# A change to a kernel

A Trainium2 kernel in raw Bass. Each change is traced through the code before it is run; then its result is given, and at the end why.

## The inputs

From the reference program:

~~~python
D_MODEL = 1024
BATCH = 1
SEQ = 512
DEPTH = 2
GRID_W = 64
Q_BLOCK = 128
HEAD_DIM = 64
EPS = 1e-6
A_HEADS = 8
A_KV_HEADS = 2
A_GROUP = A_HEADS // A_KV_HEADS
A_WIDTH = A_HEADS * HEAD_DIM
A_KV_WIDTH = A_KV_HEADS * HEAD_DIM
ROPE_THETA = 10000.0
B_WIDTH = D_MODEL // 2
B_GROUPS = 8
CONV_WIDTH = 31
EVEN_IN = A_WIDTH + 2 * A_KV_WIDTH + 2 * B_WIDTH
EVEN_MIX = A_WIDTH + B_WIDTH
C_HEADS = 8
C_HEAD_DIM = D_MODEL // (2 * C_HEADS)
C_WIDTH = 2 * C_HEADS * C_HEAD_DIM
ODD_IN = 3 * C_WIDTH
REL_BUCKETS = 32
REL_MAX_DIST = 128
MOE_GROUPS = 4
MOE_PER_GROUP = 8
MOE_EXPERTS = MOE_GROUPS * MOE_PER_GROUP
MOE_TOPK = 2
MOE_HIDDEN = 512
MOE_BLOCK = 128
N_EVEN = (DEPTH + 1) // 2
N_ODD = DEPTH // 2
kernel_name = 'hybrid_gqa_conformer_diffattn_hmoe_encoder'
_drawn_inputs = setup_inputs
def setup_inputs(seed: int = 0) -> dict:
    key = jax.random.key(seed)
    ks = jax.random.split(key, 32)
    f32 = jnp.float32
    def nrm(k, shape, scale):
        return jax.random.normal(k, shape, f32) * scale
    def gain(k, shape):
        return 1.0 + 0.02 * jax.random.normal(k, shape, f32)
    D = D_MODEL
    return {
        'x': jax.random.normal(ks[0], (BATCH, SEQ, D), f32),
        'norm_mix': gain(ks[1], (DEPTH, D)),
        'norm_ffn': gain(ks[2], (DEPTH, D)),
        'norm_final': gain(ks[3], (D,)),
        'ev_w_in': nrm(ks[4], (N_EVEN, D, EVEN_IN), D ** -0.5),
        'ev_q_norm': gain(ks[5], (N_EVEN, HEAD_DIM)),
        'ev_k_norm': gain(ks[6], (N_EVEN, HEAD_DIM)),
        'ev_conv_w': nrm(ks[7], (N_EVEN, CONV_WIDTH, B_WIDTH), CONV_WIDTH ** -0.5),
        'ev_conv_b': nrm(ks[8], (N_EVEN, B_WIDTH), 0.02),
        'ev_gn_g': gain(ks[9], (N_EVEN, B_WIDTH)),
        'ev_gn_b': nrm(ks[10], (N_EVEN, B_WIDTH), 0.02),
        'ev_w_out': nrm(ks[11], (N_EVEN, EVEN_MIX, D), EVEN_MIX ** -0.5),
        'od_w_in': nrm(ks[12], (N_ODD, D, ODD_IN), D ** -0.5),
        'od_lam_q1': nrm(ks[13], (N_ODD, C_HEAD_DIM), 0.1),
        'od_lam_k1': nrm(ks[14], (N_ODD, C_HEAD_DIM), 0.1),
        'od_lam_q2': nrm(ks[15], (N_ODD, C_HEAD_DIM), 0.1),
        'od_lam_k2': nrm(ks[16], (N_ODD, C_HEAD_DIM), 0.1),
        'od_subln': gain(ks[17], (N_ODD, 2 * C_HEAD_DIM)),
        'od_w_out': nrm(ks[18], (N_ODD, C_WIDTH, D), C_WIDTH ** -0.5),
        'rel_bias': nrm(ks[19], (REL_BUCKETS, C_HEADS), 0.5),
        'moe_w_group': nrm(ks[20], (DEPTH, D, MOE_GROUPS), D ** -0.5),
        'moe_b_group': nrm(ks[21], (DEPTH, MOE_GROUPS), 0.01),
        'moe_w_expert': nrm(ks[22], (DEPTH, D, MOE_EXPERTS), D ** -0.5),
        'moe_b_expert': nrm(ks[23], (DEPTH, MOE_EXPERTS), 0.01),
        'moe_w1': nrm(ks[24], (DEPTH, MOE_EXPERTS, D, MOE_HIDDEN), D ** -0.5),
        'moe_w3': nrm(ks[25], (DEPTH, MOE_EXPERTS, D, MOE_HIDDEN), D ** -0.5),
        'moe_w2': nrm(ks[26], (DEPTH, MOE_EXPERTS, MOE_HIDDEN, D), MOE_HIDDEN ** -0.5),
    }
def setup_inputs(seed=0):
    import zlib
    import numpy as np
    out = dict(_drawn_inputs(seed))
    spreads = {}
    factors = {'norm_final': 9.07,
     'ev_q_norm': 5.047,
     'ev_k_norm': 4.614,
     'moe_b_group': 15.189,
     'od_subln': 3.725,
     'moe_b_expert': 2.721}
    for name, (base, spread) in spreads.items():
        noise = np.random.default_rng([zlib.crc32(name.encode()), seed]).standard_normal(out[name].shape)
        drawn = base * np.exp(spread * noise) if base else spread * noise
        out[name] = __import__('jax').numpy.asarray(drawn.astype(out[name].dtype))
    for name, factor in factors.items():
        out[name] = (out[name] * factor).astype(out[name].dtype)
    return out
~~~

## The kernel

This version passes the check below. Parts that the changes do not touch are left out, as marked.

~~~python
import math
P = 128
T, D = 512, 1024
TT, KD = T // P, D // P
DEPTH = 2
HD = 64
A_HEADS, A_KV = 8, 2
A_HEADS_PER_KV = A_HEADS // A_KV
CONV_W = 31
C_HEADS = 8
NG, NPG, NE = 4, 8, 32
FH = 512
FK = FH // P
HH = FH // 2
SLOT = 64
NBLK = NE + 2 * T // SLOT
RING = 3
LAM_INIT = 0.8 - 0.6 * math.exp(-0.3 * 1)
NB_L0, NB_L1 = 6, 8
REL = 1024
RB_W = T + 3 * P
# ... lines 22 to 28 stand in the diff
C_W = _at
P_COLS = {}
_at = 0
# ... lines 32 to 37 left out
def build(nc, x, consts, params, bucket, norm_final, ev_w_in, ev_w_out, od_w_in, od_w_out, w1, w3, w2, out):
# ... lines 39 to 42 left out
    I32, U32 = mybir.dt.int32, mybir.dt.uint32
    ALU, ACT, AX = mybir.AluOpType, mybir.ActivationFunctionType, mybir.AxisListType.X
    ctx = ExitStack()
    with ctx:
        base = (nc.sbuf_base + 127) // 128 * 128
        size_of = {F32: 4, F32R: 4, BF16: 2, I32: 4, U32: 4}
        class Region:
            def __init__(self, at, size):
                self.at, self.end = at, at + size
            def take(self, name, shape, dt=F32):
                n = size_of[dt]
                for s in shape[1:]:
                    n *= s
                n = (n + 31) // 32 * 32
                t = nc.alloc_sbuf_tensor_at(name, shape, dt, offset=self.at)
                self.at += n
                assert self.at <= self.end, name
                return t
        KB = 1024
# ... lines 62 to 66 left out
        ring_at = rows_at + 16 * KB
        tail_at = ring_at + 144 * KB
        tail_size = nc.sbuf_usable_end - tail_at
        X = keep.take("X", [P, TT, D])
        CT = keep.take("CT", [P, C_W])
# ... lines 72 to 75 left out
        def cst(name):
            a, w = C_COLS[name]
            return CT[:, a:a + w]
# ... lines 79 to 82 left out
        HN = rows.take("HN", [P, TT, D])
        PT = Region(rows_at, 16 * KB).take("PT", [P, 2, TT, T])
# ... lines 85 to 87 left out
        xg = xg2[0:SLOT, :]
        xT = mw.take("xT", [P, KD, SLOT])
        hh2 = mw.take("hh2", [P, FH])
        hh = hh2[0:SLOT, :]
        sgate = mw.take("sgate", [P, FH])
        hT = mw.take("hT", [P, FK, SLOT])
        ysb = mw.take("ysb", [P, 512])
        ring = Region(ring_at, 144 * KB)
        W13, W2 = [], []
        for s in range(RING):
# ... lines 98 to 104 stand in the diff
        raw0 = m0.take("raw0", [P, 2, 4, 512])
        whi0, wlo0 = m0.take("whi0", [P, 4, 512], F32R), m0.take("wlo0", [P, 4, 512], F32R)
        zqk = m0.take("zqk", [P, TT, 640])
# ... lines 108 to 111 left out
        ctmp = Region(ring_at + 96 * KB, 8 * KB).take("ctmp", [P, 4, T])
        qT0 = m0.take("qT0", [P, 4, T])
        zeros = m0.take("zeros", [P, T])
# ... lines 115 to 126 left out
        tl = Region(tail_at, tail_size)
        bkt = tl.take("bkt", [32, REL])
        line = tl.take("line", [8, REL])
        tl = Region(tail_at, tail_size)
        P0 = tl.take("P0", [P, 3, T])
        tl = Region(tail_at, tail_size)
        Am = tl.take("Am", [P, 2, T])
        osq = tl.take("osq", [P, T])
        msum = tl.take("msum", [P, 2, T])
# ... lines 136 to 141 stand in the diff
        ssum = sm.take("ssum", [P, 64])
        rsum = sm.take("rsum", [P, 64])
        ssq = sm.take("ssq", [P, 40])
        gc = sm.take("gc", [P, 2, TT, HD])
        gs = sm.take("gs", [P, 2, TT, HD])
        sm = Region(small_at, 8 * KB)
# ... lines 148 to 151 left out
        gi = sm.take("gi", [P, TT, 8], U32)
        em = sm.take("em", [P, TT, 8])
        ei = sm.take("ei", [P, TT, 8], U32)
        r4 = sm.take("r4", [P, 12, TT])
        ohg = sm.take("ohg", [P, TT, NG])
        elw = sm.take("elw", [P, TT, NG, NPG])
        elg = sm.take("elg", [P, TT, NPG])
# ... lines 159 to 182 stand in the diff
        s_const, s_bkt, s_gfin = sem("s_const"), sem("s_bkt"), sem("s_gfin")
        s_x = [sem(f"s_x_{t}") for t in range(TT)]
        s_line_mm, s_line, s_line_st = sem("s_line_mm"), sem("s_line"), sem("s_line_st")
        s_lam = sem("s_lam")
        s_sq, s_rstd, s_hn, s_htps, s_hi, s_lo = (sem(n) for n in ("s_sq", "s_rstd", "s_hn", "s_htps", "s_hi", "s_lo"))
        s_raw = [sem("s_raw0"), sem("s_raw1")]
        s_uhi, s_ulo, s_used = sem("s_uhi"), sem("s_ulo"), sem("s_used")
        s_gdone = sem("s_gdone")
        s_gfree = [sem("s_gfree0"), sem("s_gfree1")]
        s_tab, s_tab2, s_zero0, s_conv, s_convd = sem("s_tab"), sem("s_tab2"), sem("s_zero0"), sem("s_conv"), sem("s_convd")
        s_kvT, s_kvtr = sem("s_kvT"), sem("s_kvtr")
        s_cprod, s_cadd, s_convp = sem("s_cprod"), sem("s_cadd"), sem("s_convp")
        s_zsq, s_zss, s_zrs, s_zn, s_r2, s_rope = (sem(n) for n in ("s_zsq", "s_zss", "s_zrs", "s_zn", "s_r2", "s_rope"))
        s_qktr, s_qk = sem("s_qktr"), sem("s_qk")
        s_gmean, s_gcen, s_gsq, s_gvar, s_grs, s_gnr, s_gy = (sem(n) for n in ("s_gmean", "s_gcen", "s_gsq", "s_gvar", "s_grs", "s_gnr", "s_gy"))
        s_s = [sem("s_s0"), sem("s_s1")]
        s_mx = [sem("s_mx0"), sem("s_mx1")]
        s_nmx = [sem("s_nmx0"), sem("s_nmx1")]
        s_exp = [sem("s_exp0"), sem("s_exp1")]
        s_rs = [sem("s_rs0"), sem("s_rs1")]
        s_pn = [sem("s_pn0"), sem("s_pn1")]
        s_tr = [sem("s_tr0"), sem("s_tr1")]
        s_pt = [sem("s_pt0"), sem("s_pt1")]
        s_o = [sem("s_o0"), sem("s_o1")]
        s_cathi = [sem("s_cathi0"), sem("s_cathi1")]
        s_cat = [sem("s_cat0"), sem("s_cat1")]
        s_ps2, s_kz, s_kzz, s_wb = sem("s_ps2"), sem("s_kz"), sem("s_kzz"), [sem("s_wb0"), sem("s_wb1")]
        s_osb, s_osq, s_ms, s_ors, s_on = (sem(n) for n in ("s_osb", "s_osq", "s_ms", "s_ors", "s_on"))
        s_hfa, s_hfd = sem("s_hfa"), sem("s_hfd")
        s_oln, s_orms = sem("s_oln"), sem("s_orms")
        s_mix = [sem("s_mix0"), sem("s_mix1")]
        def sems2(name):
            return [sem(f"{name}_{l}") for l in range(DEPTH)]
        s_hnst, s_lgps, s_lgT, s_lgtr, s_rt, s_M, s_gexp, s_rank, s_cnt, s_nb, s_bst, s_sel, s_idx, s_tabs = (
            sem(n) for n in ("s_hnst", "s_lgps", "s_lgT", "s_lgtr", "s_rt", "s_M", "s_gexp", "s_rank", "s_cnt", "s_nb", "s_bst",
                             "s_sel", "s_idx", "s_tabs"))
        s_w13 = [[sem(f"s_w13_{l}_{s}") for s in range(RING)] for l in range(DEPTH)]
        s_w2 = [[sem(f"s_w2_{l}_{s}") for s in range(RING)] for l in range(DEPTH)]
# ... lines 221 to 229 stand in the diff
        groups = [(ev_in, 0, 512), (ev_in, 512, 256), (ev_in, 1280, 512), (ev_in, 768, 512),
                  (ev_out, 0, 512), (ev_out, 512, 512),
                  (od_in, 0, 512), (od_in, 512, 512), (od_in, 1024, 512), (od_in, 1536, 512),
                  (od_in, 2048, 512), (od_in, 2560, 512), (od_out, 0, 512), (od_out, 512, 512)]
        FEATURE_MAJOR = {1, 2, 3, 6, 7, 8, 9}
        def stage(G):
            return (raw0, whi0, wlo0) if G < NB_L0 else (raw1, whi1, wlo1)
# ... lines 237 to 246 left out
        def split_hi(act, G, k):
# ... lines 248 to 257 left out
            act.activation(whi[:, u % 4, 0:w], raw[:, c % 2, k % 4, 0:w], ACT.Copy).then_inc(s_uhi, 1)
        def split_lo(dve, G, k):
# ... lines 260 to 263 left out
            dve.tensor_tensor(wlo[:, u % 4, 0:w], raw[:, c % 2, k % 4, 0:w],
                              whi[:, u % 4, 0:w].bitcast(F32), ALU.subtract).then_inc(s_ulo, 1)
        def dense(pe, G, hi, lo, after=None, chunk=None):
# ... lines 267 to 271 left out
            for k in range(KD):
# ... lines 273 to 276 left out
                for a in range(n_banks):
                    b = B[4 * (G % 2) + a][:, :]
                    t = slice(a * P, a * P + P)
                    for n, (wp, xp) in enumerate(((whi, hi), (wlo, hi), (whi, lo))):
# ... lines 281 to 284 left out
                        last = pe.matmul(b, lhsT, rhs, start=(k == 0 and n == 0), stop=(k == KD - 1 and n == 2))
                    if k == KD - 1:
                        last.then_inc(s_gdone, 4 // n_banks)
                if k < KD - 1:
                    last.then_inc(s_used, 1)
# ... lines 290 to 294 left out
        def bcast(ap, n):
            return ap.unsqueeze(2).broadcast_to([ap.shape[0], ap.shape[1], n])
# ... lines 297 to 305 left out
        def _(sp):
            for t in range(TT):
                sp.dma_start(X[:, t, :], x[0, t * P:t * P + P, :]).then_inc(s_x[t], 16)
            sp.dma_start(CT[:, :], consts).then_inc(s_const, 16)
# ... lines 310 to 313 left out
            def load_w13(l, s, e):
                src = slice(e, e + 1) if isinstance(e, int) else bass.ds(e, 1)
                for j, w in enumerate((w1, w3)):
                    sp.dma_start(W13[s][:, j, :, :], w[l, src].rearrange("e (k p) f -> p (e k) f", p=P)
                                 ).then_inc(s_w13[l][s], 16)
            def load_w2(l, s, e):
# ... lines 320 to 325 stand in the diff
                        load_group(sp, G)
                        if G == 2:
                            sp.wait_ge(s_line, 2)
                            sp.dma_start(line_dram, line[:, :]).then_inc(s_line_st, 16)
                        if G == 3:
                            load_w13(0, 0, 0)
                else:
                    tot = sp.snap(sp.value_load(blkI[0:1, NE:NE + 1], min_val=NE, max_val=NBLK))
# ... lines 334 to 339 stand in the diff
                            for h in range(2):
                                load_bias(sp, h)
                    for h in range(2, C_HEADS):
                        sp.wait_ge(s_mx[1], 8 * (h - 1))
                        load_bias(sp, h)
                    load_group(sp, NB_L0 + NB_L1 - 1)
# ... lines 346 to 351 stand in the diff
                load_w13(l, 2, 2)
                sp.wait_ge(s_gdone, 4 * (NB_L0 if l == 0 else NB_L0 + NB_L1))
                if l == 1:
# ... lines 355 to 360 stand in the diff
                sp.wait_ge(s_lgps, l + 1)
                sp.wait_ge(s_xg[l], 16)
                load_w2(l, 2, 2)
                sp.wait_ge(s_bst, 2 * l + 2)
                def refill(s, e):
                    done = sp.snap(sp.value_load(blkI[0:1, slice(e - 2, e - 1) if isinstance(e, int) else bass.ds(e - 2, 1)],
                                                 min_val=1, max_val=NBLK))
# ... lines 368 to 371 left out
                with sp.Fori(1, NE // RING) as i:
                    for s in range(RING):
                        refill(s, sp.snap(i * RING + s))
                for e in range(NE // RING * RING, NE):
# ... lines 376 to 381 stand in the diff
        def _(pe):
            ident = cst("ident")
            pe.wait_ge(s_const, 32)
            def transposes(i, after=None):
                for k in range(KD):
                    for t in range(TT):
                        if k == 0:
                            pe.wait_ge(s_hn, TT * i + t + 1)
                        last = pe.transpose(B[k][:, t * P:t * P + P], HN[:, t, k * P:k * P + P], ident)
                    last.then_inc(s_htps, 1)
                    if after and k in after:
                        after[k]()
            def mixer0():
# ... lines 395 to 400 left out
                def kv_transposes():
                    pe.wait_ge(s_line, 2)
                    for j in range(2):
                        pe.wait_ge(s_kvT, j + 1)
                        for t in range(TT):
                            last = pe.transpose(B[6 + j][:, t * P:t * P + P], kvT[:, j, t * P:t * P + P], ident)
                        last.then_inc(s_kvtr, 1)
# ... lines 408 to 412 left out
                for j in range(5):
                    for t in range(TT):
                        last = pe.transpose(B[j][:, t * P:t * P + P], zqk[:, t, j * P:j * P + P], ident)
                    last.then_inc(s_qktr, 1)
                pe.wait_ge(s_qk, 8)
                N = A_HEADS * TT
                for n in range(N + 4):
# ... lines 420 to 426 left out
                    if 0 <= m < N:
# ... lines 428 to 430 left out
                        for kt in range(TT):
                            last = pe.transpose(B[2 + m % 2][:, kt * P:kt * P + P], P0[:, m % 3, kt * P:kt * P + P], ident)
                        last.then_inc(s_tr[0], 1)
                    if n >= 4 and (n - 4) % 8 == 7:
# ... lines 435 to 439 left out
                        for kt in range(TT):
                            for o in range(2):
                                last = pe.matmul(B[4 + j % 2][o * HD:o * HD + HD, :], v0[:, kt, kv * HD:kv * HD + HD],
# ... lines 443 to 462 left out
            def mixer1():
# ... lines 464 to 469 left out
                def head_output(h, kts):
                    for kt in kts:
# ... lines 472 to 475 left out
                        last = pe.matmul(B[6][:, :], v1[:, kt, h * P:h * P + P], PT[:, h % 2, kt, :],
# ... lines 477 to 485 left out
                for n in range(N + 4):
# ... lines 487 to 496 left out
                    if 0 <= m < N:
# ... lines 498 to 500 left out
                        for kt in range(TT):
                            last = pe.transpose(B[4 + m % 2][:, kt * P:kt * P + P], Am[:, m % 2, kt * P:kt * P + P], ident)
                        last.then_inc(s_tr[1], 1)
# ... lines 504 to 511 left out
            def router(l):
# ... lines 513 to 520 left out
                for t in range(TT):
                    last = pe.transpose(B[1][:, t * 64:t * 64 + NG + NE], logT[:, t * P:t * P + P], ident[0:NG + NE, 0:NG + NE])
                last.then_inc(s_lgtr, 1)
                pe.wait_ge(s_M, l + 1)
                pe.wait_ge(s_cbf, 3)
                for t in range(TT):
                    for u in range(t + 1):
                        last = pe.matmul(B[2][:, t * NE:t * NE + NE], cbf[:, 0 if u == t else 1, :], Mb[:, u, :],
                                         start=u == 0, stop=u == t)
                last.then_inc(s_rank, 1)
                for t in range(TT):
                    last = pe.matmul(B[3][0:NE, 0:1], Mb[:, t, :], cbf[:, 1, 0:1], start=t == 0, stop=t == TT - 1)
                last.then_inc(s_cnt, 1)
                pe.wait_ge(s_nb, l + 1)
# ... lines 535 to 542 stand in the diff
                    pe.transpose(B[0][:, 0:P], xg2[:, 0:P], ident)
                    for k in range(1, KD):
                        last = pe.transpose(B[0][:, k * SLOT:k * SLOT + SLOT], xg[:, k * P:k * P + P], ident[0:SLOT, 0:SLOT])
                    return last
                def hidden_transposes(c):
                    bank = B[(2, 5)[c]]
                    pe.transpose(bank[:, 0:P], hh2[:, 2 * c * P:2 * c * P + P], ident)
                    return pe.transpose(bank[:, SLOT:2 * SLOT], hh[:, (2 * c + 1) * P:(2 * c + 2) * P], ident[0:SLOT, 0:SLOT])
                def expert(e, s, use):
                    at = (lambda v: slice(v, v + 1)) if isinstance(e, int) else (lambda v: bass.ds(v, 1))
                    b0 = pe.snap(pe.value_load(blkI[0:1, at(e)], min_val=0, max_val=NBLK))
                    b1 = pe.snap(pe.value_load(blkI[0:1, at(e + 1)], min_val=1, max_val=NBLK))
                    with pe.Fori(b0, b1) as b:
                        pe.wait_ge(s_w13[l][s], 32 * use)
                        pe.wait_ge(s_xT[l], b + 2)
                        for c in range(2):
                            for k in range(KD):
                                for j in range(2):
                                    last = pe.matmul(B[(1, 4)[c]][j * SLOT:j * SLOT + SLOT, 0:HH], xT[:, k, :],
                                                     W13[s][:, j, k, c * HH:c * HH + HH], start=k == 0, stop=k == KD - 1)
                            last.then_inc(s_g1[l], 1)
                        for c in range(2):
                            pe.wait_ge(s_h[l], 2 * b + c + 1)
                            hidden_transposes(c).then_inc(s_htr[l], 1)
                            if c == 0:
# ... lines 568 to 570 left out
                                pe.wait_ge(s_yev[l], b + 1)
                            pe.wait_ge(s_hT[l], 2 * b + c + 1)
                            for k in range(2 * c, 2 * c + 2):
                                for j in range(2):
                                    last = pe.matmul(B[3][j * SLOT:j * SLOT + SLOT, :], hT[:, k, :], W2[s][:, k, j * 512:j * 512 + 512],
                                                     start=k == 0, stop=k == FK - 1)
                        last.then_inc(s_g2[l], 1)
# ... lines 578 to 590 left out
        def _(act):
            def rms(i, ready):
                if i:
                    act.activation(tabw[:, 0:1], cst("eps6"), ACT.Ln)
                for t in range(TT):
                    act.wait_ge(*ready(t))
                    act.activation(HN[:, t, :], X[:, t, :], ACT.Square, accum_out=stats[:, t:t + 1]).then_inc(s_sq, 1)
                if i == 0:
                    act.wait_ge(s_const, 32)
                act.wait_ge(s_sq, (TT + 1) * i + TT)
                act.activation(stats[:, 4:8], stats[:, 0:4], ACT.Ln, scale=1.0 / D, bias=cst("eps6")).then_inc(s_sq, 1)
                act.wait_ge(s_sq, (TT + 1) * (i + 1))
                act.activation(stats[:, 8:12], stats[:, 4:8], ACT.Exp, scale=-0.5).then_inc(s_rstd, 1)
# ... lines 604 to 619 left out
            def mixer0():
# ... lines 621 to 658 left out
                for n in range(N + 3):
# ... lines 660 to 668 left out
                    if m >= 0:
# ... lines 670 to 673 left out
                        act.activation(PT[:, h % 2, :, qt * P:qt * P + P], B[2 + m % 2][:, :].rearrange("p (k q) -> p k q", k=TT),
                                       ACT.Copy).then_inc(s_pt[0], 1)
                        if m % 8 == 0 and m > 0 or m == N - 1:
                            j = (m - 1) // 8
                            act.wait_ge(s_o[0], j + 1)
                            act.activation(hi0[:, j, :], B[4 + j % 2][:, :], ACT.Copy).then_inc(s_cathi[0], 1)
                splits(4, ks=range(4))
                for c in range(4):
# ... lines 682 to 686 left out
                    act.activation(hpad[:, c, 0:T], B[7][:, :], ACT.Ln, bias=cst("eps5")).then_inc(s_grs, 1)
                for c in range(4):
                    act.wait_ge(s_grs, c + 1)
                    act.activation(hpad[:, c, 0:T], hpad[:, c, 0:T], ACT.Exp, scale=-0.5).then_inc(s_gnr, 1)
                for c in range(4):
                    act.wait_ge(s_gnr, 4 + c + 1)
                    act.activation(hpad[:, c, 0:T], sg0[:, c, :], ACT.Silu, scale=par("gng")[:, c:c + 1],
                                   bias=par("gnb")[:, c:c + 1]).then_inc(s_gy, 1)
                    act.wait_ge(s_gy, c + 1)
                    act.activation(hi0[:, 4 + c, :], hpad[:, c, 0:T], ACT.Copy).then_inc(s_cathi[0], 1)
# ... lines 697 to 703 stand in the diff
                    if G == 7:
                        def mid():
                            evacuate(6, lambda a, b: act.activation(qT1[:, a, :], b[:, :], ACT.Copy, scale=HD ** -0.5))
                    elif G == 9:
                        def mid():
                            evacuate(8, lambda a, b: act.activation(kT1[:, a, :], b[:, :], ACT.Copy))
                    elif G == 11:
                        def mid():
                            evacuate(10, lambda a, b: act.activation(v1[:, a, 0:512], b[:, :], ACT.Copy))
# ... lines 713 to 716 left out
                for n in range(N + 12):
                    if n >= 11 and n % TT == 3 and n < N + 8:
# ... lines 719 to 722 left out
                        act.activation(osb[:, h % 3, :], B[6][:, :], ACT.Copy).then_inc(s_osb, 1)
# ... lines 724 to 729 left out
                    if 0 <= m < N:
# ... lines 731 to 734 left out
                        act.activation(PT[:, h % 2, :, qt * P:qt * P + P], B[4 + m % 2][:, :].rearrange("p (k q) -> p k q", k=TT),
                                       ACT.Copy).then_inc(s_pt[1], 1)
# ... lines 737 to 744 left out
                    if n >= 13 and n % TT == 1:
# ... lines 746 to 749 left out
                        act.activation(msum[:, h % 2, :], B[7][:, :], ACT.Copy).then_inc(s_ors, 1)
                        if h % 2:
                            act.wait_ge(s_ors, h + 1)
                            act.activation(msum[:, :, :], msum[:, :, :], ACT.Ln, bias=cst("eps5")).then_inc(s_oln, 1)
                            act.wait_ge(s_oln, h // 2 + 1)
                            act.activation(msum[:, :, :], msum[:, :, :], ACT.Exp, scale=-0.5).then_inc(s_orms, 1)
                    if n >= 19 and n % (2 * TT) == 3:
                        for h in range((n - 19) // TT, (n - 19) // TT + 2):
                            act.wait_ge(s_on, h + 1)
                            act.activation(hi1[:, h, :], osb[:, h % 3, :], ACT.Copy, scale=lamt[:, 7:8]).then_inc(s_cathi[1], 1)
                splits(12, ks=range(4, KD))
                splits(13)
            def router(l):
# ... lines 763 to 768 stand in the diff
                act.wait_ge(s_lgps, l + 1)
                act.activation(logT[:, :], B[0][0:NG + NE, :], ACT.Copy).then_inc(s_lgT, 1)
                act.wait_ge(s_rt, 2 * l + 1)
                act.activation(r4[:, 8:12, :].rearrange("p a b -> p (a b)"), g8[:, :, 0:4], ACT.Exp).then_inc(s_gexp, 1)
                act.wait_ge(s_rt, 2 * l + 2)
                act.activation(r4[:, 5, :], r4[:, 4, :], ACT.Exp).then_inc(s_gexp, 1)
            def experts(l):
# ... lines 776 to 783 stand in the diff
                        act.activation(sgate[SLOT:P, c * HH:c * HH + HH], B[(1, 4)[c]][0:SLOT, 0:HH], ACT.Silu).then_inc(s_sg[l], 1)
                    for c in range(2):
                        act.wait_ge(s_htr[l], 2 * b + c + 1)
# ... lines 787 to 803 stand in the diff
        @block.vector
        def _(dve):
            dve.wait_ge(s_const, 32)
            lp = par("lam").rearrange("p (j d) -> p j d", j=4)
            for j in range(2):
                dve.tensor_tensor_reduce(out=(ssum, rsum)[j][:, :], in0=lp[:, 2 * j, :], in1=lp[:, 2 * j + 1, :], scale=1.0, scalar=0.0,
                                         op0=ALU.mult, op1=ALU.add, accum_out=lamt[:, j:j + 1]).then_inc(s_lam, 1)
            for j, name in enumerate(("tri", "ones", "triexp")):
                w = C_COLS[name][1]
                dve.tensor_copy(cbf[:, j, 0:w], cst(name)).then_inc(s_cbf, 1)
            def normalise(i):
                dve.wait_ge(s_rstd, i + 1)
                for t in range(TT):
                    dve.tensor_scalar(HN[:, t, :], X[:, t, :], stats[:, 8 + t:9 + t], None, ALU.mult).then_inc(s_hn, 1)
            def mixer_input(i, l, hi, lo):
                for k in range(KD):
                    dve.wait_ge(s_hi, KD * (i // 2) + k + 1)
                    dve.scalar_tensor_tensor(out=lo[:, k, :], in0=B[k][:, :], scalar=par("nmix")[:, l * KD + k:l * KD + k + 1],
                                             in1=hi[:, k, :].bitcast(F32), op0=ALU.mult, op1=ALU.subtract).then_inc(s_lo, 1)
# ... lines 823 to 840 left out
            def mixer0():
# ... lines 842 to 851 left out
                def conv(n):
                    for _ in range(n):
# ... lines 854 to 863 left out
                        else:
                            ins = dve.scalar_tensor_tensor(out=sg0[:, c, :], in0=hpad[:, c, w:w + T], scalar=conv_w[:, c, w:w + 1],
# ... lines 866 to 933 left out
            def mixer1():
# ... lines 935 to 970 left out
                for n in range(N):
# ... lines 972 to 974 left out
                    for m in range(2):
# ... lines 976 to 980 left out
                        dve.tensor_tensor_reduce(out=Pm[:, n % 2, m, :], in0=B[2 * m + n % 2][:, :], in1=Wb[:, h % 2, o:stop:-1],
                                                 scale=1.0, scalar=-3.0e38, op0=ALU.add, op1=ALU.max,
                                                 accum_out=mx[:, 2 * n + m:2 * n + m + 1]).then_inc(s_mx[1], 1)
                    dve.wait_ge(s_mx[1], 2 * n + 2)
                    dve.tensor_scalar(nmx[:, 2 * n:2 * n + 2], mx[:, 2 * n:2 * n + 2], -1.0, None, ALU.mult).then_inc(s_nmx[1], 1)
# ... lines 986 to 996 left out
                add_residual(1, 1)
            def router(l):
# ... lines 999 to 1004 stand in the diff
                                      ).then_inc(s_hfd, 1)
                step = [0]
                s_v = s_mv[l]
                def count(ins):
                    step[0] += 1
                    ins.then_inc(s_v, 1)
                def link(ins):
                    step[0] += 1
                    ins.then_inc(s_v, 1)
                    dve.wait_ge(s_v, step[0])
# ... lines 1015 to 1040 left out
                dve.tensor_tensor(r4[:, 4, :], em[:, :, 1], em[:, :, 0], ALU.subtract).then_inc(s_rt, 1)
# ... lines 1042 to 1046 left out
                dve.tensor_tensor(Mb[:, :, :], OH[:, :, 0, :], OH[:, :, 1, :], ALU.add).then_inc(s_M, 1)
# ... lines 1048 to 1062 left out
                link(dve.tensor_tensor(nbk[:, 1:8], nbk[:, 0:1].broadcast_to([NE, 7]), cst("thr")[0:NE, :], ALU.is_gt))
                link(dve.tensor_reduce(nbk[:, 8:9], nbk[:, 1:8], AX, ALU.add))
                link(dve.tensor_scalar(nbk[:, 9:10], nbk[:, 8:9], 1.0, None, ALU.add))
                dve.tensor_copy(nbb[:, :], nbk[:, 9:10].broadcast_to([NE, P])).then_inc(s_nb, 1)
# ... lines 1067 to 1070 left out
                link(dve.tensor_tensor(thrm[:, :, :], bcast(rk[:, 0, :], 7), cst("thr").unsqueeze(1).broadcast_to([P, 8, 7]), ALU.is_ge))
                link(dve.tensor_reduce(rk[:, 1, :], thrm[:, :, :], AX, ALU.add))
                bs = blkf[:, 0:NE].unsqueeze(1).broadcast_to([P, 8, NE])
                link(dve.tensor_tensor(pk[:, :, :, :].rearrange("p t j e -> p (t j) e"), OH[:, :, :, :].rearrange("p t j e -> p (t j) e"), bs, ALU.mult))
                link(dve.tensor_reduce(rk[:, 2, :], pk[:, :, :, :].rearrange("p t j e -> p (t j) e"), AX, ALU.add))
# ... lines 1076 to 1098 stand in the diff
                def rows():
                    dve.tensor_tensor(xT[:, :, :], B[0][:, :].rearrange("p (k s) -> p k s", k=KD), gain, ALU.mult).then_inc(s_xT[l], 1)
                dve.wait_ge(s_xtr[l], 1)
                rows()
                with dve.Fori(0, tot) as b:
                    for c in range(2):
                        dve.wait_ge(s_sg[l], 2 * b + c + 1)
                        dve.tensor_tensor(hh[:, c * HH:c * HH + HH], B[(1, 4)[c]][SLOT:P, 0:HH], sgate[SLOT:P, c * HH:c * HH + HH], ALU.mult
# ... lines 1107 to 1125 stand in the diff
                dve.scalar_tensor_tensor(out=HN[:, t, :], in0=X[:, t, :], scalar=stats[:, 8 + t:9 + t], in1=gfin[:, :],
                                         op0=ALU.mult, op1=ALU.mult).then_inc(s_hn, 1)
        @block.gpsimd
        def _(pool):
            pool.memset(kz0[:, :, :, :], 0.0).then_inc(s_zero0, 1)
            pool.memset(hpad[:, :, :], 0.0).then_inc(s_zero0, 1)
            pool.memset(zeros[:, :], 0.0).then_inc(s_zero0, 1)
            pool.wait_ge(s_const, 32)
            for j, g in enumerate(("qn", "kn")):
                pool.tensor_tensor(gc[:, j, :, :], cst("ropec").rearrange("p (t d) -> p t d", t=TT),
                                   par(g).unsqueeze(1).broadcast_to([P, TT, HD]), ALU.mult).then_inc(s_tab, 1)
# ... lines 1137 to 1139 left out
                for o in range(2):
                    pool.tensor_tensor(ov[:, :, :, o, :], sv[:, :, :, o, :], gv[:, :, 1 - o, :].unsqueeze(1).broadcast_to([P, TT, 2, 16]),
                                       ALU.mult).then_inc(s_tab2, 1)
            pool.wait_ge(s_zn, 1)
            pool.wait_ge(s_tab2, 4)
            for t in range(TT):
                for j, (a, n) in enumerate(((0, A_HEADS), (A_HEADS, A_KV))):
# ... lines 1147 to 1149 left out
                    for o in range(2):
                        last = pool.tensor_tensor(dst[:, :, :, o, :], src[:, :, :, 1 - o, :],
                                                  tab[:, :, o, :].unsqueeze(1).broadcast_to([P, n, 2, 16]), ALU.mult)
# ... lines 1153 to 1160 stand in the diff
                    continue
                pool.wait_ge(s_cprod, i + 1)
                if w >= 2:
                    pool.wait_ge(s_cadd, i - 2 * n_first + 1)
                last = w == CONV_W - 1
# ... lines 1166 to 1190 stand in the diff
            pool.wait_ge(s_gfree[0], 4 * 4)
            pool.wait_ge(s_gfree[1], 4 * 4)
# ... lines 1193 to 1199 left out
def shape_constants():
    import numpy as np
    c = np.zeros((P, C_W), np.float32)
    def put(name, value):
        a, w = C_COLS[name]
        c[:, a:a + w] = value
    p = np.arange(P)
    put("ident", np.eye(P))
    put("blk64", (p[:, None] // 64 == p[None, :] // 64) / 64.0)
    put("mean128", 1.0 / P)
    put("tri", p[:, None] < p[None, :])
    put("ones", 1.0)
# ... lines 1212 to 1218 stand in the diff
    inv = 10000.0 ** (-np.arange(16) / 16.0)
    ang = np.concatenate([np.tile((tok // 64)[:, None] * inv, 2), np.tile((tok % 64)[:, None] * inv, 2)], axis=1)
    sign = np.tile(np.repeat([-1.0, 1.0], 16), 2)
    put("ropec", np.cos(ang).reshape(TT, P, HD).transpose(1, 0, 2).reshape(P, -1))
    put("ropes", (np.sin(ang) * sign).reshape(TT, P, HD).transpose(1, 0, 2).reshape(P, -1))
    rel = np.arange(REL) - (T - 1)
    n = np.abs(rel)
    f = np.float32
    large = 8 + (np.log(np.maximum(n, 1).astype(f) / f(8)) / f(math.log(128 / 8)) * f(8)).astype(np.int32)
# ... lines 1228 to 1230 left out
def pack_params(d):
    import numpy as np
    pr = np.zeros((P, P_W), np.float32)
    def put(name, value, rows=P):
        a, w = P_COLS[name]
        pr[:rows, a:a + w] = value
# ... lines 1237 to 1267 left out
~~~

## The check

Each version is built for the chip and then run in the instruction-level simulator with its race detector on. The run must end, and the outputs must be finite and agree with the reference within bounds. A version can fail by a data race, a semaphore race, a deadlock, NaN or inf, wrong values, a read of memory that it has not written, or a refusal by the build. The simulator fills memory that was never written with NaN and refuses most reads of bytes that still belong to an earlier tile.

## Change 1, to the kernel above

~~~diff
--- before.py
+++ after.py
@@ -22,7 +22,7 @@
 C_COLS = {}
 _at = 0
 for _n, _w in (("ident", P), ("blk64", P), ("mean128", P), ("tri", P), ("ones", P), ("triexp", NE + 1),
-               ("thr", 7), ("iota", SLOT), ("tok", TT), ("eps6", 1), ("eps5", 1),
+               ("thr", 7), ("iota", SLOT), ("tok", TT), ("gcol", 1), ("jcol", 1), ("eps6", 1), ("eps5", 1),
                ("ropec", TT * HD), ("ropes", TT * HD)):
     C_COLS[_n] = (_at, _w)
     _at += _w
@@ -98,7 +98,6 @@
             W13.append(ring.take(f"w13_{s}", [P, 2, KD, FH]))
             W2.append(ring.take(f"w2_{s}", [P, FK, D]))
         hTf = Region(ring_at + 128 * KB, 16 * KB).take("hTf", [P, KD, T])
-        YG = Region(ring_at + 96 * KB, 32 * KB).take("YG", [P, 2 * TT, D])
         gfin = Region(ring_at, 4 * KB).take("gfin", [P, D])
         m0 = Region(ring_at + 32 * KB, 112 * KB)
         hi0, lo0 = m0.take("hi0", [P, KD, T], F32R), m0.take("lo0", [P, KD, T], F32R)
@@ -136,6 +135,8 @@
         tl = Region(tail_at, tail_size)
         slotsel = tl.take("slotsel", [P, 8, SLOT])
         blksel = tl.take("blksel", [P, 8, NBLK + 1])
+        blkt = tl.take("blkt", [P, 8, NBLK + 1])
+        blkg = tl.take("blkg", [P, 8, NBLK + 1])
         sm = Region(small_at, 8 * KB)
         mx = sm.take("mx", [P, 64])
         nmx = sm.take("nmx", [P, 64])
@@ -159,24 +160,26 @@
         eid = sm.take("eid", [P, TT, 2])
         OH = sm.take("OH", [P, TT, 2, NE])
         Mb = sm.take("Mb", [P, TT, NE], BF16)
-        sm2 = Region(tail_at + 4 * KB, tail_size - 4 * KB)
+        sm2 = Region(tail_at + 8 * KB, tail_size - 8 * KB)
         pk = sm2.take("pk", [P, TT, 2, NE])
         keep2 = Region(keep.at, keep.end - keep.at)
         cbf = keep2.take("cbf", [P, 3, P], BF16)
         rk = keep2.take("rk", [P, 6, 8])
         wgt = keep2.take("wgt", [P, TT, 2])
-        sloti = keep2.take("sloti", [P, 8], U32)
         idxI = keep2.take("idxI", [SLOT, NBLK + 1], U32)
         icol = keep2.take("icol", [SLOT, 1], U32)
-        passed = keep2.take("passed", [P, 1])
+        rowf = keep2.take("rowf", [P, NBLK + 1])
+        rowI = keep2.take("rowI", [P, NBLK + 1], U32)
+        gate = keep2.take("gate", [P, NBLK + 1])
+        rcol = keep2.take("rcol", [P, 1], U32)
         blkf = keep2.take("blkf", [P, NE + 1])
         blkI = keep2.take("blkI", [1, NE + 1], I32)
         nbk = keep2.take("nbk", [NE, 16])
         nbb = keep2.take("nbb", [NE, P], BF16)
         thrm = keep2.take("thrm", [P, 8, 7])
         B = [ctx.enter_context(nc.psum_tensor(f"bank{i}", [P, 512], F32)) for i in range(8)]
-        hn_dram = [nc.dram_tensor(f"hn_dram{l}", (T, D), F32, kind="Internal").ap() for l in range(DEPTH)]
-        y_dram = [nc.dram_tensor(f"y_dram{l}", (NBLK * SLOT, D), F32, kind="Internal").ap() for l in range(DEPTH)]
+        hn_dram = [nc.dram_tensor(f"hn_dram{l}", (T + SLOT, D), F32, kind="Internal").ap() for l in range(DEPTH)]
+        x_dram = [nc.dram_tensor(f"x_dram{l}", (2 * (T + SLOT), D // 2), F32, kind="Internal").ap() for l in range(DEPTH)]
         line_dram = nc.dram_tensor("line_dram", (8, REL), F32, kind="Internal").ap()
         def sem(name):
             return ctx.enter_context(nc.semaphore(name))
@@ -221,9 +224,7 @@
         s_icol, s_xg, s_xtr, s_xT, s_g1, s_sg, s_h, s_htr, s_hT, s_g2, s_yev, s_yst = (
             sems2(n) for n in ("s_icol", "s_xg", "s_xtr", "s_xT", "s_g1", "s_sg", "s_h", "s_htr", "s_hT", "s_g2", "s_yev", "s_yst"))
         s_mv = sems2("s_mv")
-        s_yg = [sem(f"s_yg_{j}") for j in range(2 * TT)]
-        s_all = sem("s_all")
-        s_mo = sems2("s_mo")
+        s_rcol, s_gsel, s_gidx, s_row, s_xst = sems2("s_rcol"), sem("s_gsel"), sem("s_gidx"), sem("s_row"), sem("s_xst")
         s_out, s_cbf, s_y0 = sem("s_out"), sem("s_cbf"), sem("s_y0")
         ev_in, ev_out = ev_w_in[0], ev_w_out[0]
         od_in, od_out = od_w_in[0], od_w_out[0]
@@ -320,6 +321,11 @@
                 src = slice(e, e + 1) if isinstance(e, int) else bass.ds(e, 1)
                 sp.dma_start(W2[s][:, :, :], w2[l, src].rearrange("e (k p) d -> p (e k) d", p=P)
                              ).then_inc(s_w2[l][s], 16)
+            def reload_x(l, tot):
+                sp.wait_ge(s_yst[l], 16 * tot + 16)
+                for t in range(TT):
+                    sp.dma_start(X[:, t, :], x_dram[l][2 * t * P:2 * (t + 1) * P, :].rearrange("(p j) n -> p (j n)", j=2)
+                                 ).then_inc(s_x[t], 16)
             for l in range(DEPTH):
                 if l == 0:
                     for G in (2, 3, 4, 5):
@@ -334,6 +340,8 @@
                     sp.wait_ge(s_g2[0], tot)
                     for G in range(NB_L0, NB_L0 + NB_L1 - 1):
                         load_group(sp, G)
+                        if G == NB_L0:
+                            reload_x(0, tot)
                         if G == NB_L0 + 1:
                             sp.wait_ge(s_rstd, 3)
                             sp.wait_ge(s_line_st, 16)
@@ -346,6 +354,8 @@
                 if l == 0:
                     sp.wait_ge(s_cat[0], 8)
                     sp.wait_ge(s_y0, 32)
+                    for q in range(DEPTH):
+                        sp.wait_ge(s_yst[q], 16)
                 else:
                     sp.wait_ge(s_o[1], C_HEADS)
                     load_w2(1, 1, 1)
@@ -355,6 +365,8 @@
                     load_w13(1, 0, 0)
                 load_w2(l, 0, 0)
                 load_w13(l, 1, 1)
+                sp.wait_ge(s_mix[l], 2 * TT)
+                sp.dma_start(x_dram[l][0:2 * T, :].rearrange("(t p j) n -> p t (j n)", p=P, j=2), X[:, :, :]).then_inc(s_xst, 16)
                 sp.wait_ge(s_hnst, 16 * l + 16)
                 if l == 0:
                     load_w2(0, 1, 1)
@@ -376,6 +388,7 @@
                     refill(e % RING, e)
             tot = sp.snap(sp.value_load(blkI[0:1, NE:NE + 1], min_val=NE, max_val=NBLK))
             sp.wait_ge(s_g2[1], tot)
+            reload_x(1, tot)
             sp.dma_start(gfin[:, :], norm_final.rearrange("(a d) -> a d", a=1).broadcast_to([P, D])).then_inc(s_gfin, 16)
             sp.wait_ge(s_out, 16 * TT)
         @block.tensor
@@ -535,8 +548,15 @@
                 pe.matmul(B[4][:, 0:NE + 1], nbb[:, :], cbf[0:NE, 2, 0:NE + 1], start=True, stop=True).then_inc(s_cnt, 1)
                 pe.wait_ge(s_sel, l + 1)
                 for j in range(8):
-                    last = pe.matmul(B[5][0:SLOT, 0:NBLK + 1], slotsel[:, j, :], blksel[:, j, :], start=j == 0, stop=j == 7)
+                    last = pe.matmul(B[5][0:SLOT, 0:NBLK + 1], slotsel[:, j, :], blkt[:, j, :], start=j == 0, stop=j == 7)
                 last.then_inc(s_idx, 1)
+                pe.wait_ge(s_gsel, l + 1)
+                for j in range(8):
+                    pe.matmul(B[6][0:SLOT, 0:NBLK + 1], slotsel[:, j, :], blkg[:, j, :], start=j == 0, stop=j == 7)
+                    pe.matmul(B[6][SLOT:P, 0:NBLK + 1], slotsel[:, j, :], blkg[:, j, :], start=j == 0, stop=j == 7)
+                for j in range(8):
+                    last = pe.matmul(B[7][SLOT:P, 0:NBLK + 1], slotsel[:, j, :], blkt[:, j, :], start=j == 0, stop=j == 7)
+                last.then_inc(s_gidx, 1)
             def experts(l):
                 pe.wait_ge(s_tabs, l + 1)
                 def row_transposes():
@@ -697,7 +717,7 @@
                 splits(4, ks=range(4, KD))
                 splits(5)
             def mixer1():
-                rms(2, lambda t: (s_mo[0], 2 * (t + 1)))
+                rms(2, lambda t: (s_x[t], 32))
                 mixer_input(2, 1, hi1)
                 splits(6)
                 for G in range(7, 12):
@@ -763,6 +783,8 @@
                 i = 2 * l + 1
                 rms(i, lambda t: (s_mix[l], t + 1 + TT))
                 act.wait_ge(s_y0, 32)
+                for q in range(DEPTH):
+                    act.wait_ge(s_yst[q], 16)
                 for k in range(1, KD, 2):
                     act.wait_ge(s_htps, KD * i + k + 1)
                     act.activation(hTf[:, k, :], B[k][:, :], ACT.Copy, scale=par("nffn")[:, l * KD + k:l * KD + k + 1]).then_inc(s_hfa, 1)
@@ -776,8 +798,7 @@
                 act.wait_ge(s_bst, 2 * l + 2)
                 tot = act.snap(act.value_load(blkI[0:1, NE:NE + 1], min_val=NE, max_val=NBLK))
                 act.activation(r4[:, 11, :], r4[:, 4, :], ACT.Copy).then_inc(s_yev[l], 1)
-                act.activation(r4[:, 10, :], r4[:, 4, :], ACT.Copy).then_inc(s_yst[l], 1)
-                y = y_dram[l].rearrange("(b s) d -> b s d", s=SLOT)
+                act.wait_ge(s_row, l + 1)
                 with act.Fori(0, tot) as b:
                     for c in range(2):
                         act.wait_ge(s_g1[l], 2 * b + c + 1)
@@ -787,17 +808,14 @@
                         act.activation(hT[:, 2 * c:2 * c + 2, :].rearrange("p k s -> p (k s)"), B[(2, 5)[c]][:, 0:2 * SLOT], ACT.Copy
                                        ).then_inc(s_hT[l], 1)
                     act.wait_ge(s_g2[l], b + 1)
-                    act.wait_ge(s_yst[l], 32 * b + 1)
-                    act.activation(ysb[:, :], B[3][:, :], ACT.Copy).then_inc(s_yev[l], 1)
-                    act.wait_ge(s_yev[l], b + 2)
-                    for j in range(2):
-                        act.dma_start(y[bass.ds(b, 1), :, j * 512:j * 512 + 512].rearrange("b s n -> (b s) n"),
-                                      ysb[j * SLOT:j * SLOT + SLOT, :]).then_inc(s_yst[l], 16)
+                    act.wait_ge(s_yst[l], 16 * b + 16)
+                    act.activation(ysb[:, :], B[3][:, :], ACT.Copy, scale=gate[:, bass.ds(b, 1)]).then_inc(s_yev[l], 1)
+                act.wait_ge(s_xT[l], act.snap(tot + 2))
             for l in range(DEPTH):
                 (mixer0, mixer1)[l]()
                 router(l)
                 experts(l)
-            rms(4, lambda t: (s_mo[1], 2 * (t + 1)))
+            rms(4, lambda t: (s_x[t], 48))
             for t in range(TT):
                 act.wait_ge(s_hn, 4 * TT + t + 1)
                 act.dma_start(out[0, t * P:t * P + P, :], HN[:, t, :]).then_inc(s_out, 16)
@@ -999,6 +1017,8 @@
                 i = 2 * l + 1
                 normalise(i)
                 dve.wait_ge(s_y0, 32)
+                for q in range(DEPTH):
+                    dve.wait_ge(s_yst[q], 16)
                 for k in range(0, KD, 2):
                     dve.wait_ge(s_htps, KD * i + k + 1)
                     dve.tensor_scalar(hTf[:, k, :], B[k][:, :], par("nffn")[:, l * KD + k:l * KD + k + 1], None, ALU.mult
@@ -1076,23 +1096,25 @@
                 link(dve.tensor_tensor(rk[:, 3, :], rk[:, 2, :], rk[:, 1, :], ALU.add))
                 link(dve.scalar_tensor_tensor(out=rk[:, 4, :], in0=rk[:, 1, :], scalar=-float(SLOT), in1=rk[:, 0, :],
                                               op0=ALU.mult, op1=ALU.add))
-                link(dve.scalar_tensor_tensor(out=rk[:, 5, :], in0=rk[:, 3, :], scalar=float(SLOT), in1=rk[:, 4, :],
-                                              op0=ALU.mult, op1=ALU.add))
-                link(dve.tensor_copy(sloti[:, :], rk[:, 5, :]))
+                link(dve.tensor_tensor(rk[:, 5, :].rearrange("p (t j) -> p t j", j=2), bcast(cst("tok"), 2),
+                                       rk[:, 4, :].rearrange("p (t j) -> p t j", j=2), ALU.subtract))
                 dve.tensor_tensor(slotsel[:, :, :], it.unsqueeze(1).broadcast_to([P, 8, SLOT]), bcast(rk[:, 4, :], SLOT), ALU.is_equal)
                 link(dve.tensor_tensor(blksel[:, :, :], it[:, 0:NBLK + 1].unsqueeze(1).broadcast_to([P, 8, NBLK + 1]), bcast(rk[:, 3, :], NBLK + 1), ALU.is_equal))
-                for t in range(TT):
-                    last = dve.tensor_scalar(blksel[:, 2 * t:2 * t + 2, :], blksel[:, 2 * t:2 * t + 2, :], cst("tok")[:, t:t + 1], None, ALU.mult)
-                    if t < TT - 1:
-                        count(last)
-                last.then_inc(s_sel, 1)
+                dve.tensor_tensor(blkt[:, :, :], blksel[:, :, :], bcast(rk[:, 5, :], NBLK + 1), ALU.mult).then_inc(s_sel, 1)
                 dve.wait_ge(s_idx, l + 1)
-                dve.tensor_copy(idxI[:, :], B[5][0:SLOT, 0:NBLK + 1]).then_inc(s_tabs, 1)
+                dve.tensor_scalar(idxI[:, :], B[5][0:SLOT, 0:NBLK + 1], cst("gcol")[0:SLOT, :], None, ALU.add).then_inc(s_tabs, 1)
+                dve.tensor_tensor(blkg[:, :, :], blksel[:, :, :], bcast(wgt[:, :, :].rearrange("p t j -> p (t j)"), NBLK + 1), ALU.mult
+                                  ).then_inc(s_gsel, 1)
                 dve.wait_ge(s_hnst, 16 * l + 16)
                 link(dve.memset(xg2[SLOT:P, 0:P], 0.0))
                 link(dve.memset(hh2[SLOT:P, 0:P], 0.0))
                 link(dve.memset(hh2[SLOT:P, 2 * P:3 * P], 0.0))
                 dve.memset(r4[:, 3, :], 0.0).then_inc(s_xT[l], 1)
+                dve.wait_ge(s_gidx, l + 1)
+                dve.tensor_copy(gate[:, :], B[6][:, 0:NBLK + 1])
+                link(dve.tensor_scalar(rowf[0:SLOT, :], B[5][0:SLOT, 0:NBLK + 1], 2.0, None, ALU.mult))
+                link(dve.tensor_scalar(rowf[SLOT:P, :], B[7][SLOT:P, 0:NBLK + 1], 2.0, None, ALU.mult))
+                dve.tensor_tensor(rowI[:, :], rowf[:, :], cst("jcol").broadcast_to([P, NBLK + 1]), ALU.add).then_inc(s_row, 1)
             def experts(l):
                 tot = dve.snap(dve.value_load(blkI[0:1, NE:NE + 1], min_val=NE, max_val=NBLK))
                 gain = bcast(par("nffn")[:, l * KD:l * KD + KD], SLOT)
@@ -1107,19 +1129,10 @@
                                           ).then_inc(s_h[l], 1)
                     dve.wait_ge(s_xtr[l], b + 2)
                     rows()
-            def combine(l):
-                for t in range(TT):
-                    for j in range(2):
-                        dve.wait_ge(s_yg[2 * t + j], 16 * (l + 1))
-                        if j:
-                            dve.wait_ge(s_mo[l], 2 * t + 1)
-                        dve.scalar_tensor_tensor(out=X[:, t, :], in0=YG[:, 2 * t + j, :], scalar=wgt[:, t, j:j + 1], in1=X[:, t, :],
-                                                 op0=ALU.mult, op1=ALU.add).then_inc(s_mo[l], 1)
             for l in range(DEPTH):
                 (mixer0, mixer1)[l]()
                 router(l)
                 experts(l)
-                combine(l)
             dve.wait_ge(s_rstd, 5)
             dve.wait_ge(s_gfin, 16)
             for t in range(TT):
@@ -1153,8 +1166,8 @@
             last.then_inc(s_r2, 1)
             pool.wait_ge(s_zero0, 3)
             for l in range(DEPTH):
-                pool.dma_start(y_dram[l][NE * SLOT:NBLK * SLOT, :].rearrange("(p a) (h n) -> p (a h) n", p=P, n=T),
-                               zeros[:, :].unsqueeze(1).broadcast_to([P, (NBLK - NE) * SLOT // P * D // T, T])).then_inc(s_y0, 16)
+                pool.dma_start(hn_dram[l][T:T + SLOT, :].rearrange("s (h n) -> (s h) n", h=2), zeros[:, :]).then_inc(s_y0, 16)
+                pool.dma_start(x_dram[l][2 * T:2 * (T + SLOT), :], zeros[:, :]).then_inc(s_yst[l], 16)
             for i, (w, c) in enumerate(pool_taps):
                 n_first = 4 - DVE_CHUNKS
                 if w == 0:
@@ -1166,25 +1179,29 @@
                 pool.tensor_tensor(sg0[:, c, :], sg0[:, c, :], ctmp[:, i % 4, :], ALU.add).then_inc(s_convp if last else s_cadd, 1)
             def experts(l):
                 pool.wait_ge(s_hn, (2 * l + 2) * TT)
-                pool.dma_start(hn_dram[l].rearrange("(t p) d -> p t d", p=P), HN[:, :, :]).then_inc(s_hnst, 16)
+                pool.dma_start(hn_dram[l][0:T, :].rearrange("(t p) d -> p t d", p=P), HN[:, :, :]).then_inc(s_hnst, 16)
                 pool.wait_ge(s_tabs, l + 1)
                 tot = pool.snap(pool.value_load(blkI[0:1, NE:NE + 1], min_val=NE, max_val=NBLK))
                 pool.wait_ge(s_hnst, 16 * l + 16)
-                more = pool.snap(tot + 1)
-                with pool.Fori(0, more) as b:
+                def gather(b):
                     pool.wait_ge(s_xT[l], b + 1)
-                    pool.tensor_copy(icol[:, :], idxI[:, bass.ds(b, 1)]).then_inc(s_icol[l], 1)
+                    pool.tensor_copy(icol[:, :], idxI[:, bass.ds(b, 1)] if not isinstance(b, int) else idxI[:, b:b + 1]).then_inc(s_icol[l], 1)
                     pool.wait_ge(s_hnst, 16 * l + 16)
                     pool.wait_ge(s_icol[l], b + 1)
                     pool.indirect_dma_start(out=xg2[0:SLOT, :], out_offset=None, in_=hn_dram[l],
                                             in_offset=bass.IndirectOffsetOnAxis(ap=icol[:, :], axis=0)).then_inc(s_xg[l], 16)
-                pool.wait_ge(s_yst[l], 32 * tot + 1)
-                pool.tensor_tensor(passed[:, :], CT[:, 0:1], CT[:, 0:1], ALU.mult).then_inc(s_all, 1)
-                pool.wait_ge(s_all, l + 1)
-                pool.wait_ge(s_y0, 32)
-                for j in range(2 * TT):
-                    pool.indirect_dma_start(out=YG[:, j, :], out_offset=None, in_=y_dram[l],
-                                            in_offset=bass.IndirectOffsetOnAxis(ap=sloti[:, j:j + 1], axis=0)).then_inc(s_yg[j], 16)
+                gather(0)
+                pool.wait_ge(s_row, l + 1)
+                pool.wait_ge(s_xst, 16 * l + 16)
+                with pool.Fori(0, tot) as b:
+                    gather(pool.snap(b + 1))
+                    pool.wait_ge(s_yst[l], 16 * b + 16)
+                    pool.tensor_copy(rcol[:, :], rowI[:, bass.ds(b, 1)]).then_inc(s_rcol[l], 1)
+                    pool.wait_ge(s_xst, 16 * l + 16)
+                    pool.wait_ge(s_rcol[l], b + 1)
+                    pool.wait_ge(s_yev[l], b + 2)
+                    pool.indirect_dma_start(out=x_dram[l], out_offset=bass.IndirectOffsetOnAxis(ap=rcol[:, :], axis=0),
+                                            in_=ysb[:, :], in_offset=None, compute_op=ALU.add).then_inc(s_yst[l], 16)
             experts(0)
             pool.wait_ge(s_rstd, 3)
             pool.memset(kz1[:, :, :, :], 0.0).then_inc(s_kzz, 1)
@@ -1212,7 +1229,9 @@
     put("triexp", p[:, None] < np.arange(NE + 1)[None, :])
     put("thr", SLOT * (1.0 + np.arange(7)))
     put("iota", np.arange(SLOT))
-    put("tok", p[:, None] + P * np.arange(TT)[None, :])
+    put("tok", p[:, None] + P * np.arange(TT)[None, :] - T)
+    put("gcol", (T + p % SLOT)[:, None])
+    put("jcol", (2 * (T + p % SLOT) + p // SLOT)[:, None])
     put("eps6", 1e-6)
     put("eps5", 1e-5)
     tok = np.arange(T)
~~~

### Trace

1. Hunks in order.
- Constants: `gcol` and `jcol` columns are added to CT.
- YG (ring +96 KB) is dropped.
- Tail: `blkt` and `blkg` are added, and `pk` moves to tail +8 KB.
- keep2: `sloti` and `passed` go; `rowf`, `rowI`, `gate`, `rcol` come.
- DRAM: `hn_dram` gains 64 rows; `x_dram` (1152 x 512) replaces `y_dram`.
- Semaphores: `s_rcol`, `s_gsel`, `s_gidx`, `s_row`, `s_xst` come; `s_yg`, `s_all`, `s_mo` go.
- SP: `reload_x`, the X store, and waits on `s_yst`.
- PE: index matmuls into B[5], B[6], B[7].
- ACT: the `ysb` write is scaled by `gate`; rms waits move to `s_x`; a closing wait on `s_xT`.
- DVE: new tables; `combine` is removed.
- Pool: zero rows, `gather`, and an accumulating scatter.
- `tok` becomes token - 512.

2. Space. The tail holds slotsel 8*64*4 = 2048, then blksel, blkt and blkg at 8*49*4 = 1568 each, ending at 6752, below pk at 8192. pk takes 1024 and ends at 9216. Am 4096 + osq 2048 + msum 4096 = 10240 already fits that tail. keep2 grows by 224*3 + 32 - 64 = 640 bytes and CT by 8 before rounding. The size of `keep` is in left-out lines, so that total cannot be formed.

3. Index arithmetic. `rk[:, 5]` = (token - 512) - s, with s = `rk[:, 4]`. The B[5] sum is token - 512 - s for a filled slot and 0 for an empty one. Adding `gcol` = 512 + s gives token, or 512 + s when empty. All are below 576, and the fp32 integers are exact. Could the extra gather, column tot, leave the table? tot is at most 48, the table has 49 columns, and an all-empty column gives rows 512..575.

4. Scatter rows. Partition p = 64j + s gets 2*(token - 512 - s) + 2*(512 + s) + j = 2*token + j, or 2*(512 + s) + j when empty. ysb partition 64j + s holds columns 512j on, from `B[3][j*SLOT:...]` with `W2[s][:, k, j * 512:...]`. The x_dram layout `(t p j) n` agrees. The Trainium skill's DMA page says a repeated index in one accumulating scatter loses an addend. A block belongs to one expert, a token's two experts differ, and each padding row has its own s and j, so none repeats.

5. Padding values. Empty slots gather rows 512..575, zeroed by `hn_dram[l][T:T + SLOT, :]` ... `s_y0`. Shape: 64 rows by two halves = 128 x 512, equal to `zeros`. The gather itself has no wait on s_y0; is it ordered? The DVE router has `dve.wait_ge(s_y0, 32)` before the instruction that raises `s_tabs`, on which pool waits. Their gate is a zero sum, so empty slots add 0*0. This closes.

6. Life of `zeros`. Four DMAs read it. The SP weight loads from `load_w13(l, 2, 2)` on, the ACT and the DVE writes of hTf now wait for `s_y0` 32 and both `s_yst[q]` 16.

7. PE tables. B[6] runs two interleaved groups, partitions 0-63 and 64-127. The PSUM page makes zero regions per bank and quadrant, so neither `start` clears the other. Are B[6] and B[7] still being read as transposes? k = 6 is evacuated by DVE and k = 7 by ACT into hTf, and the logits come from hTf; the router's matmul lines are left out. DVE has its own copy behind it before `s_gsel`, and ACT has passed `s_lgT`. B[5] is read again for `rowf` while PE may enter experts: the first write of B[5] is `hidden_transposes(1)` after `s_h` >= 2, which DVE raises after those linked reads.

8. DVE dependencies. `blksel` and `rk[:,5]` are linked before `blkt`. `slotsel` carries no increment, but the link on the following blksel holds DVE, and VectorE is strict FIFO, so `s_sel` comes later. `gate` also has no increment; two linked instructions and the one raising `s_row` follow it. `rowf` halves are linked before `rowI`. Removing `count(last)` alters `step` and `s_v` together. Each VectorE instruction has at most one PSUM input, and starts match partitions (64 with 64 for B[7] and rowf).

9. s_xT values. The r4 memset gives 1, the first rows() 2, and loop trip b gives b + 3, so the end is tot + 2. gather(0) needs 1, gather(1) needs 2, and gather(tot) needs tot + 1. ACT ends at `tot + 2`, exactly met.

10. Pool loop. Trip 0: gather(1) after rows 0; `s_yst` >= 16 from zeros; rcol is copied; `s_rcol` 1; `s_yev` 2; the scatter raises s_yst to 32. Trip 5: gather(6) needs s_xT 7, raised by DVE trip 4; s_yst 96; s_yev 7. The last trip brings s_yst to 16*tot + 16. Cycle? DVE trip b needs s_xtr b + 2, hence gather(b+1), which is issued before scatter b. ACT trip b needs scatter b-1 and PE's g2. Scatter b needs ACT b. PE's `s_yev` >= b + 1 refers to the preceding ACT trip. No cycle.

11. Accumulating writes. The DMA page warns that another accumulate's or a plain DMA's write that lands between an accumulate's read and its write is lost. Each scatter waits for the full increment of its predecessor, and `s_xst` holds the first behind the X store. The issuing queue is gpsimd, which supports accumulate. rcol and ysb are rewritten only after `16 * b + 16`.

12. SP order and X. The store follows `s_mix[l]` >= 8, the final count implied by the rms waits up to t + 1 + TT = 8. No load of layer `l`'s own mixer stands behind it, because `s_gdone` was already waited. For l = 1, reload_x(0) follows load_group of G = 6 (NB_L0 = 6). Does G = 6 need rms(2)? raw1 has two chunks and KD/4 = 2 chunks per group; the wait inside load_group is left out. G = 7, which needs splits of G = 6, comes after the reload. s_x[t] goes 16, 32, 48, matching both rms calls. Of X's readers, ACT Square and DVE normalise precede the gather chain through `s_hn`, and the X store precedes the scatters through `s_xst`.

13. HN against the expert buffers. `xg2[SLOT:P]` is cleared only after `s_hnst`, suggesting mw shares space with HN. rms rewrites HN after s_x (all scatters have read ysb) and after `s_xT` tot + 2 (the last gather and the xT write). PE's last reads precede s_g2. Closed.

14. New operands. `scale=gate[:, bass.ds(b, 1)]` is an SBUF [128,1] fp32 pointer, legal for ACTIVATE, but its offset is register-held. Other dynamic operands are tensor inputs, and the Trainium skill does not say whether a pointer scalar may be register-held. `compute_op=ALU.add` with fp32 on both sides needs no cast.

15. Weighing. No unordered pair, cycle or wrong row appears. The riskiest new access is the accumulating scatter, closed by `pool.wait_ge(s_yst[l], 16 * b + 16)` and the wait on `s_xst`. What remains is a build refusal over the dynamic scale or the unseen `keep` size. The forecast is a pass.

Verdict before the run: it passes the check (chance of passing: 77 in 100).

### Result

The version passed the check. It also gave the right result on a Trainium2 chip.

## Why change 1 passed

A near version failed with a data race:

~~~text
RaceCondition: Single-core race (core 0)
WRITE(HN_55) without proper synchronization with prior op WRITE(xT_59) which is DVE instruction #482, but this WRITE is only synchronized with DVE instructions through #481.
Prior Instruction I-6148 : DVE TensorTensor wait:S[s_xtr_0]>=R[DVE_tmp_6145] out=[dt.float32@xT_59_set:[[512, 128], [1, 512]]] in=[dt.float32@bank0_set:[[512, 128], [1, 512]], dt.float32@PR_51_set+16:[[1209, 128], [1, 8], [0, 64]]] op=AluOpType.mult  update:S[s_xT_0]++1
[cut]
~~~

From that version to this one:

~~~diff
--- before.py
+++ after.py
@@ -811,4 +811,5 @@
                     act.wait_ge(s_yst[l], 16 * b + 16)
                     act.activation(ysb[:, :], B[3][:, :], ACT.Copy, scale=gate[:, bass.ds(b, 1)]).then_inc(s_yev[l], 1)
+                act.wait_ge(s_xT[l], act.snap(tot + 2))
             for l in range(DEPTH):
                 (mixer0, mixer1)[l]()
~~~

The easiest place to break is the reuse of HN's bytes. In the old kernel `rms(2)` waited on `s_mo`, which DVE raised in `combine`, after its last `rows()`. The change deletes `combine`, so ACT now waits on `s_x` 32, raised by `reload_x`.

That chain is one write short. `reload_x` needs `s_yst` 16*tot+16, so scatter tot-1. Before that scatter, pool's `gather(pool.snap(b + 1))` with b = tot-1 waits only for `s_xT` tot+1. The last `rows()` waits for `s_xtr` tot+1, multiplies spare column tot's rows, which PE has transposed into `B[0]`, by the gain into `xT` and raises `s_xT` to tot+2; nothing on that path waits for it.

`act.wait_ge(s_xT[l], act.snap(tot + 2))` closes the gap before `HN[:, t, :]` is written by Square.

The near version lacks only that line. Its message names a write of HN against DVE's TensorTensor into xT, updating `s_xT_0`, synchronised through #481 but not #482: one write short, as counted. The message does not print the HN writer; it is likely ACT's Square in `rms(2)`. The deciding rule comes from the code and the message: a write into shared bytes must be ordered after every earlier write there.

The trace in hindsight. The forecast was right. Step 13 decided it, using the count in step 9: it names tot + 2 as guarding the last xT write before HN is rewritten. Its overlap of HN and the expert buffers was an inference from left-out lines; the message confirms it for xT. The result settles step 14's doubt over the register-held `scale=gate[:, bass.ds(b, 1)]` and step 2's unseen `keep` total: both build. Step 12's "raw1 has two chunks" and its wait inside `load_group`, step 7's router matmul, and step 13's PE reads rest on left-out lines. Step 15 ranked the accumulating scatter as riskiest; its closing waits hold, but the near run failed at step 13's place instead.

To carry over. When a change removes a consumer whose semaphore also ordered buffer reuse, count whether the replacement chain covers the last trip's write, especially where a loop prefetches one item beyond its work.
